# A change to a kernel

A Trainium2 kernel in raw Bass. Each change is traced through the code before it is run; then its result is given, and at the end why.

## The inputs

From the reference program:

~~~python
D_MODEL = 1024
BATCH = 1
SEQ = 256
DEPTH = 4
N_MIXERS = 3
N_FOX_LAYERS = (DEPTH + 2) // 3
N_HGRN_LAYERS = (DEPTH + 1) // 3
N_CONV_LAYERS = DEPTH // 3
FOX_HEADS = 16
FOX_HEAD_DIM = D_MODEL // FOX_HEADS
FOX_BLOCK = 128
FOX_IN_WIDTH = 3 * D_MODEL + FOX_HEADS
FORGET_BIAS_INIT = 1.0
HGRN_EXPAND = 128
HGRN_HEADS = D_MODEL // HGRN_EXPAND
HGRN_KEY_DIM = HGRN_EXPAND
HGRN_VAL_DIM = D_MODEL // HGRN_HEADS
HGRN_KEY_WIDTH = HGRN_HEADS * HGRN_KEY_DIM
HGRN_VAL_WIDTH = HGRN_HEADS * HGRN_VAL_DIM
HGRN_IN_WIDTH = 2 * HGRN_KEY_WIDTH + 2 * HGRN_VAL_WIDTH
HGRN_CHUNK = 64
CONV_WIDTH = 3
N_GROUPS = 4
EXPERTS_PER_GROUP = 8
N_EXPERTS = N_GROUPS * EXPERTS_PER_GROUP
TOP_K = 2
EXPERT_DIM = 256
DEEPNORM_ALPHA = (2 * DEPTH) ** 0.25
DEEPNORM_BETA = (8 * DEPTH) ** -0.25
LN_EPS = 1e-5
RMS_EPS = 1e-6
kernel_name = 'hybrid_fox_hgrn2_shortconv_hmoe_deepnorm'
_drawn_inputs = setup_inputs
def setup_inputs(seed: int = 0) -> dict:
    key = jax.random.key(seed)
    ks = jax.random.split(key, 22)
    d = D_MODEL
    return {
        'x': _normal(ks[0], (BATCH, SEQ, d), 1.0),
        'ln_mix_g': 1.0 + _normal(ks[1], (DEPTH, d), 0.02),
        'ln_mix_b': _normal(ks[2], (DEPTH, d), 0.02),
        'ln_ffn_g': 1.0 + _normal(ks[3], (DEPTH, d), 0.02),
        'ln_ffn_b': _normal(ks[4], (DEPTH, d), 0.02),
        'fox_w_in': _normal(ks[5], (N_FOX_LAYERS, d, FOX_IN_WIDTH), d ** -0.5),
        'fox_b_f': FORGET_BIAS_INIT + _normal(ks[6], (N_FOX_LAYERS, FOX_HEADS), 0.1),
        'fox_w_out': _normal(ks[7], (N_FOX_LAYERS, d, d), d ** -0.5 * DEEPNORM_BETA),
        'hgrn_w_in': _normal(ks[8], (N_HGRN_LAYERS, d, HGRN_IN_WIDTH), d ** -0.5),
        'hgrn_lb_logits': _normal(ks[9], (DEPTH, HGRN_KEY_WIDTH), 0.1),
        'hgrn_norm_g': 1.0 + _normal(ks[10], (N_HGRN_LAYERS, HGRN_VAL_DIM), 0.02),
        'hgrn_w_out': _normal(ks[11], (N_HGRN_LAYERS, HGRN_VAL_WIDTH, d), HGRN_VAL_WIDTH ** -0.5 * DEEPNORM_BETA),
        'conv_w_in': _normal(ks[12], (N_CONV_LAYERS, d, 3 * d), d ** -0.5),
        'conv_w': _normal(ks[13], (N_CONV_LAYERS, CONV_WIDTH, d), CONV_WIDTH ** -0.5),
        'conv_w_out': _normal(ks[14], (N_CONV_LAYERS, d, d), d ** -0.5 * DEEPNORM_BETA),
        'moe_w_group': _normal(ks[15], (DEPTH, d, N_GROUPS), d ** -0.5),
        'moe_b_group': _normal(ks[16], (DEPTH, N_GROUPS), 0.01),
        'moe_w_expert': _normal(ks[17], (DEPTH, d, N_EXPERTS), d ** -0.5),
        'moe_b_expert': _normal(ks[18], (DEPTH, N_EXPERTS), 0.01),
        'moe_w_gate': _normal(ks[19], (DEPTH, N_EXPERTS, d, EXPERT_DIM), d ** -0.5),
        'moe_w_up': _normal(ks[20], (DEPTH, N_EXPERTS, d, EXPERT_DIM), d ** -0.5),
        'moe_w_down': _normal(ks[21], (DEPTH, N_EXPERTS, EXPERT_DIM, d), EXPERT_DIM ** -0.5 * DEEPNORM_BETA),
    }
def setup_inputs(seed=0):
    import zlib
    import numpy as np
    out = dict(_drawn_inputs(seed))
    spreads = {}
    factors = {'fox_b_f': 3.877,
     'hgrn_lb_logits': 6.402,
     'hgrn_norm_g': 7.12,
     'moe_b_group': 8.0,
     'moe_b_expert': 8.0}
    for name, (base, spread) in spreads.items():
        noise = np.random.default_rng([zlib.crc32(name.encode()), seed]).standard_normal(out[name].shape)
        drawn = base * np.exp(spread * noise) if base else spread * noise
        out[name] = __import__('jax').numpy.asarray(drawn.astype(out[name].dtype))
    for name, factor in factors.items():
        out[name] = (out[name] * factor).astype(out[name].dtype)
    return out
~~~

## The kernel

This version passes the check below. Parts that the changes do not touch are left out, as marked.

~~~python
import math
from contextlib import ExitStack
import numpy as np
import concourse.bass as bass
from concourse import mybir
F32 = mybir.dt.float32
I32 = mybir.dt.int32
ACT = mybir.ActivationFunctionType
ALU = mybir.AluOpType
AX = mybir.AxisListType.X
P = 128
D = 1024
KD = D // P
T = 256
TC = T // P
DEPTH = 4
HEADS, HD = 16, 64
HH, HK = 8, 128
CW = 3
NG, EG = 4, 8
NE = NG * EG
ED = 256
FC = ED // P
HB = 512
NH = D // HB
# ... lines 26 to 28 left out
QE = 4
W = P // QE
NQ = NE // QE
NW = T // W
GU = 4
QU = GU + FC
# ... lines 35 to 37 left out
EARLY = 3
FIRST_EARLY = QU - EARLY
WINDOW_LIMIT = W
MORE = (NW - 1) * NQ
FREE = 1
KINDS = [layer % 3 for layer in range(DEPTH)]
IN_UNITS = {0: 6, 1: 8, 2: 6}
HGRN_ORDER = [2, 3, 0, 1, 4, 5, 6, 7]
MIX_UNITS = {k: n + NH for k, n in IN_UNITS.items()}
MIX_BASE = [sum(MIX_UNITS[k] for k in KINDS[:l]) + (NQ * QU - EARLY) * l for l in range(DEPTH)]
MOE_BASE = [MIX_BASE[l] + MIX_UNITS[KINDS[l]] for l in range(DEPTH)]
LEVELS = [64, 32, 16, 8, 4, 2, 1]
NL = len(LEVELS) + 1
def constants():
    i, j = np.arange(P)[:, None], np.arange(P)[None, :]
    parts = {
# ... lines 54 to 60 stand in the diff
    for m in LEVELS:
        block_i, block_j = i // (2 * m), j // (2 * m)
        mid = block_j * 2 * m + m
        later = (j >= mid) & (i >= mid) & (i <= j)
        earlier = (j < mid) & (i > j) & (i < mid)
# ... lines 66 to 70 left out
    at, n = {}, 0
    for name, a in parts.items():
        at[name] = (n, n + a.shape[1])
        n += a.shape[1]
    return np.concatenate([np.asarray(a, np.float32) for a in parts.values()], 1), at
CONST, CONST_AT = constants()
EARLY_AT = 6160
O_AT = EARLY_AT + UNIT
class Fills:
    def __init__(self):
        self.no, self.bank, self.drainer, self.count = {}, {}, {}, {}
        self.of = {"A": 0, "V": 0}
        self.user, self.before = {}, {}
    def add(self, key, bank, drainer):
        self.no[key] = len(self.no) + 1
        self.bank[key], self.drainer[key] = bank, drainer
        self.of[drainer] += 1
        self.count[key] = self.of[drainer]
        self.before[key] = self.user.get(bank)
        self.user[bank] = key
    def mark(self, name, banks):
        self.before[name] = [self.user[b] for b in banks if b in self.user]
def plan():
    f = Fills()
    turn = [0]
    def rot(n, base=0):
        turn[0] += 1
        return base + turn[0] % n
    def transposed_x(j):
# ... lines 100 to 111 stand in the diff
            f.add(("cum", l), rot(8), "V")
            for h in range(NH):
                for c in range(TC):
                    f.add(("v", l, h, c), rot(8), "A")
            for h in range(HEADS + 3):
                if h < HEADS:
                    f.add(("S", l, h), rot(8), "V")
                if 2 <= h < HEADS + 2:
                    f.add(("PT", l, h - 2), rot(8), "A")
# ... lines 121 to 132 stand in the diff
                for half in range(2):
                    f.add(("kT", l, c, half), rot(8), "A")
            for name in "ig":
                for h in range(NH):
                    for c in range(TC):
                        f.add((name, l, h, c), rot(8), "A")
            for h in range(HH + 2):
# ... lines 140 to 143 left out
                if 1 <= h <= HH:
                    f.add(("X", l, h - 1), rot(8), "A")
                    for c in range(TC):
                        for b in range(2):
                            f.add(("sc", l, h - 1, c, b), rot(8), "V")
                if h >= 2:
# ... lines 150 to 156 stand in the diff
                for half in range(2):
                    f.add(("oT", l, c, half), rot(4), "AV"[half])
        f.mark(("z banks", l), range(4, 8))
        transposed_x(2 * l)
# ... lines 161 to 168 stand in the diff
    with ExitStack() as ctx:
        def sb(name, shape, dt=F32):
            return ctx.enter_context(nc.sbuf_tensor(name, shape, dt))
        def sem(name):
# ... lines 173 to 175 left out
        xT = sb("xT", [P, KD, T])
        affine = sb("affine", [P, 2, D])
        const = sb("const", [P, CONST.shape[1]])
        work = sb("work", [P, EARLY_AT + EARLY * UNIT])
# ... lines 180 to 184 left out
        most = sb("most", [P, DEPTH], I32)
        psum = ctx.enter_context(nc.psum_tensor("psum", [P, 8, HB], F32))
# ... lines 187 to 189 left out
        alpha_i, causal, iota, rev = (table(n) for n in ("alpha", "causal", "iota", "rev"))
# ... lines 191 to 206 left out
        lf_t = region(work, O_AT + 544, [TC, HEADS])
        lf_z = region(work, O_AT + 576, [TC, HEADS])
# ... lines 209 to 217 left out
        fg = region(work, 4096, [TC, D])
# ... lines 219 to 243 left out
        ve = region(small, 28, [TC])
        lnv = region(small, 30, [TC])
        rstd = region(small, 32, [TC])
# ... lines 247 to 261 left out
        cmax = region(small, 236, [1])
# ... lines 263 to 267 left out
        picked = region(work, 5120, [TC, NE])
        gates = region(work, 5184, [TC, NE])
        rank = region(work, 5248, [TC, NE])
# ... lines 271 to 274 left out
        const_in, x_in, b_in, w_r_in, wf_in, taps_in, lb_in, cum_in, norm_in = (
# ... lines 276 to 280 left out
        bank_filled = sem("bank_filled")
        drained_by = {"A": sem("drained_act"), "V": sem("drained_dve")}
        x_ready, z_ready = sem("x_ready"), sem("z_ready")
        var_ready, seed_ready = sem("var_ready"), sem("seed_ready")
        ones_set = sem("ones_set")
        dve_step, act_step = sem("dve_step"), sem("act_step")
        lfz_ready, lfe_ready, lf_ready = sem("lfz_ready"), sem("lfe_ready"), sem("lf_ready")
        nmax_ready, p_ready = sem("nmax_ready"), sem("p_ready")
        fg_ready, log_ready = sem("fg_ready"), sem("log_ready")
# ... lines 290 to 294 left out
        dge_ready, ege_ready, picked_ready, most_ready = (sem(n) for n in ("dge_ready", "ege_ready", "picked_ready", "most_ready"))
# ... lines 296 to 306 left out
        def drained(key):
            return drained_by[FILLS.drainer[key]], FILLS.count[key]
        def bank(key, n=HB, at=0):
            return psum[:, FILLS.bank[key], at:at + n]
        def landed(n):
            return unit_in[n % RING], 32 * (n // RING + 1)
        def slot(n):
            return ring[:, n % RING, :]
# ... lines 315 to 337 left out
        def _(sp):
# ... lines 339 to 356 left out
            def quad_unit(l, e0, u, to, into):
                if u < GU:
                    dst = to.rearrange("p (t e k) -> p t e k", t=2, e=QE)
                    step = KD // GU * ED
# ... lines 361 to 413 left out
        def _(pool):
# ... lines 415 to 428 left out
            for l in range(DEPTH):
# ... lines 430 to 449 left out
                elif kind == 1:
                    for h in range(HH):
                        pool.wait_ge(*drained(("E", l, h, TC - 1, 1)))
# ... lines 453 to 457 left out
                        nc.gpsimd.tensor_tensor(e, e, kT[:, h, 0:P], ALU.mult).then_inc(kd_ready, 1)
# ... lines 459 to 462 left out
        def _(pe):
# ... lines 464 to 466 left out
            def free(key):
                before = FILLS.before[key]
                for b in before if isinstance(before, list) else [before] if before else []:
                    pe.wait_ge(*drained(b))
            def transposes(key, parts):
                free(key)
                for i, t in enumerate(parts):
                    last = nc.tensor.transpose(bank(key, P, i * P), t, ident)
                last.then_inc(bank_filled, 1)
# ... lines 476 to 483 stand in the diff
                    for half in range(2):
                        transposes(("xT", j, c, half), [xk[:, 4 * half + i, :] for i in range(4)])
            def wait_xT(j, c=TC - 1):
                pe.wait_ge(*drained(("xT", j, c, 0)))
                pe.wait_ge(*drained(("xT", j, c, 1)))
            def weights_unit(l, n, name, m0):
                pe.wait_ge(*landed(n))
                w = slot(n).rearrange("p (k c) -> p k c", k=KD)
                for m in range(2):
                    key = (name, l, m0 + m)
                    free(key)
                    for s in range(2):
                        at = (2 * m + s) * P
                        for k in range(KD):
# ... lines 498 to 507 stand in the diff
                        last = nc.tensor.matmul(bank(key), xT[:, k, c * P:(c + 1) * P], w[:, k, :],
                                                start=(k == 0), stop=(k == KD - 1))
                    last.then_inc(bank_filled, 1)
            def residual(chunks=range(TC)):
                for c in chunks:
                    for h in range(NH):
                        nc.tensor.matmul(psum[:, 4 + NH * c + h, :], alpha_i, x[:, c, h * HB:(h + 1) * HB],
                                         start=True, stop=False, skip_group_check=True)
            def output_projection(l, lhs):
                for h in range(NH):
                    n = MOE_BASE[l] - NH + h
                    pe.wait_ge(*landed(n))
                    w = slot(n).rearrange("p (k c) -> p k c", k=KD)
                    for c in range(TC):
                        for k in range(KD):
                            last = nc.tensor.matmul(psum[:, 4 + NH * c + h, :], lhs[:, k, c * P:(c + 1) * P], w[:, k, :],
                                                    start=False, stop=(k == KD - 1), skip_group_check=True)
                        if h == NH - 1:
                            last.then_inc(z_ready, 1)
                    if h == 0:
                        last.then_inc(half_ready, 1)
            def o_transposes(l, ready):
                for c in range(TC):
                    pe.wait_ge(*ready(c))
                    for half in range(2):
                        transposes(("oT", l, c, half),
# ... lines 534 to 541 stand in the diff
                for c in range(TC):
                    for k in range(KD):
                        last = nc.tensor.matmul(bank(key, HEADS, c * HEADS), xT[:, k, c * P:(c + 1) * P], wf[:, k, :],
                                                start=(k == 0), stop=(k == KD - 1))
                last.then_inc(bank_filled, 1)
# ... lines 547 to 554 left out
                nc.tensor.matmul(psum[0:HEADS, FILLS.bank[key], P:T], lf[:, 1, :], tri,
                                 start=False, stop=True).then_inc(bank_filled, 1)
                for m in range(2):
                    tokens_unit(l, base + 4 + m, "v", m)
                pe.wait_ge(*drained(("q", l, 3)))
                pe.wait_ge(*drained(("k", l, 3)))
                pe.wait_ge(*drained(("v", l, 1, 1)))
                pe.wait_ge(cum_in, 32 * (j + 1))
                for h in range(HEADS + 3):
                    if h < HEADS:
# ... lines 565 to 567 left out
                        nc.tensor.matmul(bank(key, T, P), qa[0:66, h, P:T], ka[0:66, h, :],
                                         start=True, stop=True).then_inc(bank_filled, 1)
                    if 2 <= h < HEADS + 2:
# ... lines 571 to 574 left out
                        for i in range(3):
                            last = nc.tensor.transpose(bank(key, P, i * P), sm[:, g % 3, i * P:(i + 1) * P], ident)
                        last.then_inc(bank_filled, 1)
                    if h >= 3:
# ... lines 579 to 581 left out
                        pe.wait_ge(*drained(("PT", l, g)))
                        pair = slice((g // 2) * P, (g // 2 + 1) * P)
                        nc.tensor.matmul(bank(key, P), pT[:, g % 2, 0:P], v_sb[:, 0, pair], start=True, stop=True)
                        nc.tensor.matmul(bank(key, P, P), pT[:, g % 2, P:T], v_sb[:, 0, pair], start=True, stop=False)
                        nc.tensor.matmul(bank(key, P, P), pT[:, g % 2, T:3 * P], v_sb[:, 1, pair],
                                         start=False, stop=True).then_inc(bank_filled, 1)
                o_transposes(l, lambda c: drained(("O", l, HEADS - 1)))
                free(("z banks", l))
                residual()
# ... lines 591 to 598 stand in the diff
                    for s, name in enumerate(("lb", "omlb")):
# ... lines 600 to 607 stand in the diff
                    for half in range(2):
                        pe.wait_ge(fg_ready, TC * half + c + 1)
                        transposes(("kT", l, c, half),
                                   [fg[:, c, (4 * half + i) * P:(4 * half + i + 1) * P] for i in range(4)])
                for m in range(2):
                    tokens_unit(l, base + 4 + m, "i", m)
                for m in range(2):
                    tokens_unit(l, base + 6 + m, "g", m)
                pe.wait_ge(*drained(("q", l, 3)))
                pe.wait_ge(log_ready, 4)
                pe.wait_ge(*drained(("i", l, 1, 1)))
                for h in range(HH + 2):
                    if h < HH:
                        for c in range(TC):
                            for b in range(2):
# ... lines 623 to 625 left out
                                if b == 0 or c == 0:
                                    last = nc.tensor.matmul(bank(key), lfh, spans[:, b * HB:(b + 1) * HB], start=True, stop=True)
                                else:
                                    nc.tensor.matmul(bank(key, 3 * P), lfh, spans[:, HB:HB + 3 * P], start=True, stop=True)
                                    last = nc.tensor.matmul(bank(key, P, 3 * P), lfh, tri, start=True, stop=True)
                                last.then_inc(bank_filled, 1)
                    if 1 <= h <= HH:
# ... lines 633 to 639 left out
                        for c in range(TC):
                            for b in range(2):
                                key = ("sc", l, g, c, b)
                                free(key)
                                for i in range(4):
# ... lines 645 to 648 left out
                                    last = nc.tensor.matmul(bank(key, P, i * P), kk, qq, start=True, stop=True)
                                last.then_inc(bank_filled, 1)
                    if h >= 2:
# ... lines 652 to 654 left out
                        pe.wait_ge(*drained(("X", l, g)))
# ... lines 656 to 659 left out
                        nc.tensor.matmul(bank(key, P, P), scT[:, g % 2, 1, :], ih[1],
                                         start=False, stop=True).then_inc(bank_filled, 1)
                o_transposes(l, lambda c: (on_ready, c + 1))
                free(("z banks", l))
                residual()
                pe.wait_ge(*drained(("oT", l, 1, 0)))
                pe.wait_ge(*drained(("oT", l, 1, 1)))
                output_projection(l, xT)
# ... lines 668 to 674 stand in the diff
                pe.wait_ge(y_conv, 4)
                output_projection(l, yT)
            def gather(sems, n, par, half):
                pe.wait_ge(sems["sel_ready"], n + 1)
                pe.wait_ge(sems["xw_ready"], n * 2 + (half + FREE))
                for i in range(4):
                    for c in range(TC):
                        xk = x[:, c, :].rearrange("p (m k) -> p k m", k=KD)[:, 4 * half + i, :]
                        last = nc.tensor.matmul(psum[:, 1, i * P:(i + 1) * P], xk, sel[:, par, c, :],
                                                start=(c == 0), stop=(c == TC - 1))
                last.then_inc(sems["gathered"], 1)
            def quad(sems, n, par, slots, ahead, last_quad):
                pe.wait_ge(sems["h_ready"], n + FREE)
                for u in range(GU):
# ... lines 689 to 692 left out
                    for kk in range(KD // GU):
                        k = u * (KD // GU) + kk
                        for e in range(QE):
                            rows = slice(W * e, W * (e + 1))
                            last = nc.tensor.matmul(psum[rows, 0, :].rearrange("p (t f) -> p t f", t=2),
                                                    xw[:, par, k, rows], w[:, e, kk],
                                                    start=(k == 0), stop=(k == KD - 1))
                    last.then_inc(sems["unit_used"], 1)
# ... lines 701 to 706 left out
                for c in range(TC):
                    last = nc.tensor.transpose(psum[:, 3, (FC + c) * P:(FC + c + 1) * P], selg[:, par, c, :], ident)
# ... lines 709 to 713 left out
                for h in range(NH):
                    pe.wait_ge(*slots[GU + h][1])
                    w = slots[GU + h][0].rearrange("p (e j c) -> p e j c", e=QE, j=FC)
                    for j in range(FC):
                        for e in range(QE):
                            rows = slice(W * e, W * (e + 1))
                            last = nc.tensor.matmul(psum[rows, 2 + h, :], hT[:, j, rows], w[:, e, j],
# ... lines 721 to 723 left out
                    for c in range(TC):
                        last = nc.tensor.matmul(psum[:, 4 + NH * c + h, :], hT[:, FC + c, :], y_sb[:, h * HB:(h + 1) * HB],
                                                start=False, stop=last_quad, skip_group_check=True)
                        if last_quad and sems is first and h == NH - 1:
                            last.then_inc(z_ready, 1)
                    if last_quad and sems is first and h == 0:
                        last.then_inc(half_ready, 1)
                if sems is more:
                    last.then_inc(more["combined"], 1)
# ... lines 733 to 745 left out
            def experts_more(l, runs):
                with pe.Fori(0, NW - 1) as w:
                    with pe.Fori(0, NQ) as q:
                        n = runs * MORE + w * NQ + q
                        gather(more, n, 0, 0)
# ... lines 751 to 760 stand in the diff
                    hgrn(l)
                else:
                    convolution(l)
                pe.wait_ge(w_r_in, 32 * (l + 1))
                for c in range(TC):
                    x_transposes(2 * l, [c])
# ... lines 767 to 769 left out
                    for k in range(KD):
                        last = nc.tensor.matmul(bank(("logits", l), NG + NE, c * 64), xT[:, k, c * P:(c + 1) * P],
                                                w_router[:, k, :], start=(k == 0), stop=(k == KD - 1))
                    if c == TC - 1:
                        last.then_inc(bank_filled, 1)
# ... lines 775 to 778 left out
                nc.tensor.matmul(bank(key, NE), strict, picked[:, 0, :], start=True, stop=True)
                nc.tensor.matmul(bank(key, NE, NE), ones, picked[:, 0, :], start=True, stop=False)
                nc.tensor.matmul(bank(key, NE, NE), strict, picked[:, 1, :], start=False, stop=True)
                nc.tensor.matmul(bank(key, NE, 2 * NE), ones, picked[:, 0, :], start=True, stop=False)
                nc.tensor.matmul(bank(key, NE, 2 * NE), ones, picked[:, 1, :], start=False, stop=True).then_inc(bank_filled, 1)
# ... lines 784 to 791 stand in the diff
            def step(ins):
                steps[0] += 1
                ins.then_inc(act_step, 1)
                act.wait_ge(act_step, steps[0])
# ... lines 796 to 803 stand in the diff
                            drain(key, xT[:, 4 * half:4 * half + 4, c * P:(c + 1) * P],
                                  bank(key).rearrange("p (k t) -> p k t", k=4))
            def o_drains(l):
                for c in range(TC):
                    key = ("oT", l, c, 0)
                    drain(key, xT[:, 0:4, c * P:(c + 1) * P], bank(key).rearrange("p (k t) -> p k t", k=4))
            def inverse_roots(of, mid, to, ready, n, done):
                act.wait_ge(ready, n)
                step(nc.scalar.activation(mid, of, ACT.Ln))
# ... lines 813 to 824 stand in the diff
                    for s in range(2):
                        ins = nc.scalar.activation(qa[0:HD, 4 * m + s:4 * m + s + 3:2, :],
# ... lines 827 to 832 stand in the diff
                for h in range(NH):
                    for c in range(TC):
                        drain(("v", l, h, c), v_sb[:, c, h * HB:(h + 1) * HB], bank(("v", l, h, c)))
                for h in range(HEADS + 2):
                    if h >= 2:
                        drain(("PT", l, h - 2), pT[:, h % 2, :], bank(("PT", l, h - 2), 3 * P))
                    if h < HEADS:
                        act.wait_ge(nmax_ready, j * HEADS + h + 1)
                        for c in range(TC):
                            cols = slice(0, P) if c == 0 else slice(P, 3 * P)
                            e = sm[:, h % 3, cols]
                            ins = nc.scalar.activation(e, e, ACT.Exp, scale=-1.0,
                                                       bias=nmax[:, h % 3, c:c + 1], accum_out=psums[:, h, c:c + 1])
                        ins.then_inc(p_ready, 1)
                o_drains(l)
            def hgrn(l):
                for h in range(NH):
                    for s, name in enumerate(("lb", "omlb")):
# ... lines 851 to 857 stand in the diff
                    for half in range(2):
                        key = ("kT", l, c, half)
                        drain(key, kT[:, 4 * half:4 * half + 4, c * P:(c + 1) * P],
                              bank(key).rearrange("p (k t) -> p k t", k=4), ACT.Copy, scale=-1.0, bias=1.0)
                        f = fg[:, c, half * HB:(half + 1) * HB]
                        nc.scalar.activation(f, f, ACT.Ln).then_inc(log_ready, 1)
                for name, to, func in (("i", i_sb, ACT.Copy), ("g", sg_sb, ACT.Silu)):
                    for h in range(NH):
                        for c in range(TC):
                            drain((name, l, h, c), to[:, c, h * HB:(h + 1) * HB], bank((name, l, h, c)), func)
                for h in range(HH + 2):
                    if h < HH:
                        for c in range(TC):
                            for b in range(2):
                                key = ("E", l, h, c, b)
                                drain(key, qk[:, h % 2, c, 4 * b:4 * b + 4, :],
                                      bank(key).rearrange("p (i t) -> p i t", i=4), ACT.Exp)
                    if 1 <= h <= HH:
                        drain(("X", l, h - 1), scT[:, (h - 1) % 2, 2, :], bank(("X", l, h - 1), P))
                    if h >= 2:
                        g = h - 2
                        act.wait_ge(*filled(("pv", l, g)))
                        act.wait_ge(ssq_ready, g)
                        for c in range(TC):
                            ins = nc.scalar.activation(square[:, c, :], bank(("pv", l, g), P, c * P), ACT.Square,
                                                       accum_out=ssq[:, c, g:g + 1])
                        ins.then_inc(ssq_ready, 1)
                inverse_roots(ssq, ssq_t, rms, ssqe_ready, 1, rms_seed)
                o_drains(l)
# ... lines 887 to 891 left out
            def tokens(sems, n, par, half):
                act.wait_ge(sems["gathered"], n * 2 + half + 1)
                nc.scalar.activation(xw[:, par, 4 * half:4 * half + 4, :], psum[:, 1, :].rearrange("p (k s) -> p k s", k=4),
                                     ACT.Copy).then_inc(sems["xw_ready"], 1)
            def quad(sems, n, par, ahead):
# ... lines 897 to 902 left out
                nc.scalar.activation(y_sb[:, HB:D], psum[:, 3, :], ACT.Copy).then_inc(sems["y1_ready"], 1)
# ... lines 904 to 914 left out
                        n = runs * MORE + w * NQ + q
                        tokens(more, n, 0, 0)
                        tokens(more, n, 0, 1)
                        quad(more, n, 0, False)
# ... lines 919 to 925 stand in the diff
            runs = 0
            for l in range(DEPTH):
                if KINDS[l] == 0:
                    attention(l, KINDS[:l].count(0))
                elif KINDS[l] == 1:
                    hgrn(l)
# ... lines 932 to 945 stand in the diff
            steps = [0]
            def step(ins):
                steps[0] += 1
                ins.then_inc(dve_step, 1)
                dve.wait_ge(dve_step, steps[0])
            def over(t, n):
                return t.unsqueeze(len(t.shape)).to_broadcast([*t.shape, n])
            def x_drains(j):
                key = ("xT", j, 1, 1)
                dve.wait_ge(*filled(key))
                v.tensor_copy(xT[:, 4:8, P:T], bank(key).rearrange("p (k t) -> p k t", k=4)).then_inc(drained_by["V"], 1)
            def o_drains(l):
                for c in range(TC):
                    key = ("oT", l, c, 1)
                    dve.wait_ge(*filled(key))
                    v.tensor_copy(xT[:, 4:8, c * P:(c + 1) * P],
                                  bank(key).rearrange("p (k t) -> p k t", k=4)).then_inc(drained_by["V"], 1)
# ... lines 963 to 967 left out
            def norm(j):
                dve.wait_ge(affine_in, 32 * (j + 1))
                dve.wait_ge(half_ready, j + 1)
                for c in range(TC):
                    v.bn_stats(stats[:, c, 0, :], psum[:, 4 + NH * c, :])
                for c in range(TC):
                    dve.wait_ge(z_ready, TC * j + c + 1)
                    z = [psum[:, 4 + NH * c + h, :] for h in range(NH)]
                    step(v.bn_stats(stats[:, c, 1, :], z[1]))
                    step(v.bn_aggr(mv[:, c, :], stats[:, c, :, :]))
                    v.tensor_scalar(ve[:, c:c + 1], mv[:, c, 1:2], LN_EPS, None, ALU.add).then_inc(var_ready, 1)
                    for h in range(NH):
                        ins = v.scalar_tensor_tensor(out=x[:, c, h * HB:(h + 1) * HB], in0=z[h], scalar=mv[:, c, 0:1],
                                                     in1=affine[:, 0, h * HB:(h + 1) * HB], op0=ALU.subtract, op1=ALU.mult)
                    step(ins)
                    dve.wait_ge(seed_ready, TC * j + c + 1)
                    refine(rstd[:, c:c + 1], ve[:, c:c + 1], nt[:, c:c + 1])
                    v.scalar_tensor_tensor(out=x[:, c, :], in0=x[:, c, :], scalar=rstd[:, c:c + 1], in1=affine[:, 1, :],
                                           op0=ALU.mult, op1=ALU.add).then_inc(x_ready, 1)
            def attention(l, j):
# ... lines 988 to 1008 left out
                v.tensor_scalar(cum[0:HEADS, 1, :], c16, -1.0, None, ALU.mult).then_inc(drained_by["V"], 1)
                if l == 0:
                    lower_bounds()
                for h in range(HEADS + 3):
# ... lines 1013 to 1018 left out
                        v.tensor_tensor(s, causal, bank(key, 3 * P), ALU.subtract).then_inc(drained_by["V"], 1)
# ... lines 1020 to 1022 left out
                    if h >= 3:
# ... lines 1024 to 1031 left out
                        ins.then_inc(drained_by["V"], 1)
                o_drains(l)
            def lower_bounds():
# ... lines 1035 to 1042 left out
                step(v.tensor_reduce(lb_m, lb_e[:, 1:l + 1, :].rearrange("p r k -> p k r"), AX, ALU.add))
                step(v.tensor_tensor(lb_v[:, 0, :], lb_m, lb_s, ALU.mult))
                step(v.tensor_scalar(lb_v[:, 1, :], lb_v[:, 0, :], -1.0, 1.0, ALU.mult, ALU.add))
            def hgrn(l):
                for s in range(2):
                    v.tensor_tensor(lb_diag[:, s].rearrange("p k m -> p (k m)").rearrange("p (m k) -> p m k", k=KD),
                                    over(ident, KD), lb_v[:, s, :].unsqueeze(1).to_broadcast([P, P, KD]),
                                    ALU.mult).then_inc(diag_ready, 1)
                for h in range(NH):
                    for c in range(TC):
                        f, cols = fg[:, c, h * HB:(h + 1) * HB], slice(h * HB, (h + 1) * HB)
                        dve.wait_ge(*drained(("fg", l, h, c)))
                        step(v.tensor_tensor(f, f, lbs[:, 1, cols], ALU.mult))
                        v.tensor_tensor(f, f, lbs[:, 0, cols], ALU.add).then_inc(fg_ready, 1)
                dve.wait_ge(norm_in, 16)
                for h in range(NH):
                    for c in range(TC):
                        g = sg_sb[:, c, h * HB:(h + 1) * HB].rearrange("p (h v) -> p h v", v=HK)
                        dve.wait_ge(*drained(("g", l, h, c)))
                        v.tensor_tensor(g, g, norm_g.unsqueeze(1).to_broadcast([P, 4, HK]), ALU.mult).then_inc(sg_ready, 1)
                dve.wait_ge(sg_ready, 4)
                for h in range(HH + 2):
                    if h < HH:
                        dve.wait_ge(*drained(("E", l, h, TC - 1, 1)))
# ... lines 1067 to 1071 left out
                        v.tensor_tensor(e, e, qT[:, h, P:T], ALU.mult).then_inc(qd_ready, 1)
# ... lines 1073 to 1102 left out
            def convolution(l):
                dve.wait_ge(taps_in, 16 * CW)
                dve.wait_ge(pad_set, 1)
                for m in range(4):
# ... lines 1107 to 1114 left out
                    for w in range(CW):
                        for k in (2 * m, 2 * m + 1):
# ... lines 1117 to 1119 left out
                            else:
                                ins = v.scalar_tensor_tensor(out=yT[:, k, :], in0=z, scalar=tap, in1=yT[:, k, :],
# ... lines 1122 to 1124 left out
            def first_best(*searches):
                for part in range(5):
                    for of, n, largest, at, ranks, onehot in searches:
                        if part == 0:
                            ins = v.tensor_reduce(largest, of, AX, ALU.max)
                        elif part == 1:
                            ins = v.tensor_tensor(ranks, of, over(largest, n), ALU.is_equal)
                        elif part == 2:
                            back = rev[:, 0:n].unsqueeze(1).unsqueeze(1).to_broadcast([P, TC, of.shape[2], n])
                            ins = v.tensor_tensor(ranks, ranks, back, ALU.mult)
                        elif part == 3:
                            ins = v.tensor_reduce(at, ranks, AX, ALU.max)
                        else:
                            ins = v.tensor_tensor(onehot, ranks, over(at, n), ALU.is_equal)
# ... lines 1139 to 1141 left out
            def router(l):
# ... lines 1143 to 1146 left out
                v.tensor_tensor(lg, bank(key, P).rearrange("p (c e) -> p c e", c=TC)[:, :, 0:NG + NE],
                                b_router[:, l, :].unsqueeze(1).to_broadcast([P, TC, NG + NE]), ALU.add).then_inc(drained_by["V"], 1)
                dve.wait_ge(*drained(key))
# ... lines 1150 to 1158 left out
                v.tensor_tensor(picked, a1, a2, ALU.add).then_inc(picked_ready, 1)
                step(v.tensor_tensor(m2, m2, og, ALU.mult))
                v.tensor_reduce(dge[:, :, NG], m2, AX, ALU.add).then_inc(dge_ready, 1)
                dve.wait_ge(ege_ready, l + 1)
                step(v.tensor_reduce(gsum, ege[:, :, 0:NG], AX, ALU.add))
                step(v.scalar_tensor_tensor(out=den, in0=ege[:, :, NG], scalar=1.0, in1=gsum, op0=ALU.add, op1=ALU.mult))
                step(v.reciprocal(w1, den))
                step(v.tensor_tensor(w2, w1, ege[:, :, NG], ALU.mult))
                v.tensor_tensor(a1, a1, over(w1, NE), ALU.mult)
                step(v.tensor_tensor(a2, a2, over(w2, NE), ALU.mult))
# ... lines 1169 to 1180 stand in the diff
                s = sel[:, par].rearrange("p c (e w) -> p c e w", e=QE)
                g = selg[:, par].rearrange("p c (e w) -> p c e w", e=QE)
                v.tensor_tensor(s, over(rank[:, :, bass.ds(e0, QE)], W),
                                iota.unsqueeze(1).unsqueeze(1).to_broadcast([P, TC, QE, W]),
                                ALU.is_equal).then_inc(sems["sel_made"], 1)
                dve.wait_ge(sems["sel_made"], n + 1)
                v.tensor_tensor(g, s, over(gates[:, :, bass.ds(e0, QE)], W), ALU.mult).then_inc(sems["sel_ready"], 1)
            def quad(sems, n, ahead):
# ... lines 1189 to 1191 left out
                v.tensor_tensor(h_sb, silu_g, psum[:, 0, ED:2 * ED], ALU.mult).then_inc(sems["h_ready"], 1)
                dve.wait_ge(sems["hT_filled"], n + (1 + FREE))
                v.tensor_copy(hT, psum[:, 3, :].rearrange("p (i s) -> p i s", i=FC + TC)).then_inc(sems["hT_ready"], 1)
                dve.wait_ge(sems["unit_used"], n * QU + (GU + 1 + spare(sems)))
                v.tensor_copy(y_sb[:, 0:HB], psum[:, 2, :]).then_inc(sems["y0_ready"], 1)
# ... lines 1197 to 1202 stand in the diff
                             lambda: select(first, i * 2 + (n0 + par + 1), i * (2 * QE) + (par + 1) * QE, 1 - par))
                for par in range(2):
                    q = NQ - 2 + par
                    quad(first, n0 + q, (lambda: select(first, n0 + q + 1, (q + 1) * QE, 1 - par)) if par == 0 else None)
            def experts_more(l, runs):
                dve.wait_ge(z_ready, TC * (2 * l + 2))
                with dve.Fori(0, NW - 1) as w:
                    v.tensor_scalar(rank, rank, float(-W), None, ALU.add).then_inc(more["shifted"], 1)
# ... lines 1211 to 1219 left out
            x_drains(-1)
# ... lines 1221 to 1251 left out
~~~

## The check

Each version is built for the chip and then run in the instruction-level simulator with its race detector on. The run must end, and the outputs must be finite and agree with the reference within bounds. A version can fail by a data race, a semaphore race, a deadlock, NaN or inf, wrong values, a read of memory that it has not written, or a refusal by the build. The simulator fills memory that was never written with NaN and refuses most reads of bytes that still belong to an earlier tile.

## Change 1, to the kernel above

~~~diff
--- before.py
+++ after.py
@@ -54,7 +54,7 @@
         "tri": i <= j, "ones": np.ones((P, P)), "strict": i < j,
         "alpha": np.eye(P) * ALPHA,
         "causal": np.concatenate([(j > i) * BIG, np.zeros((P, P)), (j > i) * BIG], 1),
-        "iota": np.broadcast_to(np.arange(W), (P, W)),
+        "iota": np.broadcast_to(1 + np.arange(W), (P, W)),
         "rev": np.broadcast_to(EG - np.arange(EG), (P, EG)),
     }
     spans, masks = [], []
@@ -100,12 +100,26 @@
         for c in range(TC):
             for half in range(2):
                 f.add(("xT", j, c, half), rot(4), "V" if (c, half) == (1, 1) else "A")
-    transposed_x(-1)
+    def start(l):
+        j = 2 * l - 1
+        for c in range(TC):
+            for half in range(2):
+                f.add(("xT", j, c, half), half, "V" if (c, half) == (1, 1) else "A")
+            if KINDS[l] == 1:
+                if c:
+                    for h in range(NH):
+                        f.add(("lb", l, h), rot(4, 4), "A")
+                        f.add(("omlb", l, h), rot(4, 4), "A")
+                f.add(("fg", l, 0, c), 2 + c, "A")
+        if KINDS[l] != 1:
+            for m in range(2):
+                f.add(({0: "q", 2: "b"}[KINDS[l]], l, m), 2 + m, "A")
     for l in range(DEPTH):
         kind = KINDS[l]
+        start(l)
         if kind == 0:
             for name, drainer in (("q", "A"), ("k", "V")):
-                for m in range(4):
+                for m in range(2 if name == "q" else 0, 4):
                     f.add((name, l, m), rot(8), drainer)
                 if name == "q":
                     f.add(("f", l), rot(8), "V")
@@ -121,12 +135,8 @@
                 if h >= 3:
                     f.add(("O", l, h - 3), rot(8), "V")
         elif kind == 1:
-            for h in range(NH):
-                f.add(("lb", l, h), rot(8), "A")
-                f.add(("omlb", l, h), rot(8), "A")
-            for h in range(NH):
-                for c in range(TC):
-                    f.add(("fg", l, h, c), rot(8), "A")
+            for c in range(TC):
+                f.add(("fg", l, 1, c), rot(8), "A")
             for m in range(4):
                 f.add(("q", l, m), rot(8), "A")
             for c in range(TC):
@@ -150,7 +160,7 @@
                     f.add(("pv", l, h - 2), rot(8), "V")
         else:
             for name, drainer in (("b", "A"), ("c", "A"), ("h", "V")):
-                for m in range(4):
+                for m in range(2 if name == "b" else 0, 4):
                     f.add((name, l, m), rot(8), drainer)
         if kind != 2:
             for c in range(TC):
@@ -161,8 +171,6 @@
         f.add(("logits", l), rot(4), "V")
         f.add(("rank", l), rot(4), "V")
         f.mark(("moe banks", l), range(4))
-        if l < DEPTH - 1:
-            transposed_x(2 * l + 1)
     return f
 FILLS = plan()
 def build(nc, a, out):
@@ -476,8 +484,7 @@
             def x_transposes(j, chunks=range(TC)):
                 for c in chunks:
                     if j < 0:
-                        if c == 0:
-                            pe.wait_ge(x_in, 16)
+                        pe.wait_ge(x_in, 16)
                     else:
                         pe.wait_ge(x_ready, TC * j + c + 1)
                     xk = x[:, c, :].rearrange("p (m k) -> p k m", k=KD)
@@ -498,10 +505,24 @@
                             last = nc.tensor.matmul(bank(key, T, s * T), w[:, k, at:at + P], xT[:, k, :],
                                                     start=(k == 0), stop=(k == KD - 1))
                     last.then_inc(bank_filled, 1)
-            def tokens_unit(l, n, name, h):
+            def weights_unit_chunk(l, n, name, c):
                 pe.wait_ge(*landed(n))
                 w = slot(n).rearrange("p (k c) -> p k c", k=KD)
-                for c in range(TC):
+                for m in range(2):
+                    key = (name, l, m)
+                    if c == 0:
+                        free(key)
+                    for s in range(2):
+                        at = (2 * m + s) * P
+                        for k in range(KD):
+                            last = nc.tensor.matmul(bank(key, P, s * T + c * P), w[:, k, at:at + P], xT[:, k, c * P:(c + 1) * P],
+                                                    start=(k == 0), stop=(k == KD - 1))
+                    if c == TC - 1:
+                        last.then_inc(bank_filled, 1)
+            def tokens_unit(l, n, name, h, chunks=range(TC)):
+                pe.wait_ge(*landed(n))
+                w = slot(n).rearrange("p (k c) -> p k c", k=KD)
+                for c in chunks:
                     key = (name, l, h, c)
                     free(key)
                     for k in range(KD):
@@ -534,8 +555,7 @@
                                    [o_sb[:, c, (4 * half + i) * P:(4 * half + i + 1) * P] for i in range(4)])
             def attention(l, j):
                 base = MIX_BASE[l]
-                for m in range(2):
-                    weights_unit(l, base + m, "q", 2 * m)
+                weights_unit(l, base + 1, "q", 2)
                 key = ("f", l)
                 free(key)
                 pe.wait_ge(wf_in, 32 * (j + 1))
@@ -591,8 +611,7 @@
                 pe.wait_ge(*drained(("oT", l, 1, 0)))
                 pe.wait_ge(*drained(("oT", l, 1, 1)))
                 output_projection(l, xT)
-            def hgrn(l):
-                base = MIX_BASE[l]
+            def lower_bound_rows(l):
                 pe.wait_ge(diag_ready, 2)
                 flat = lb_diag.rearrange("p s m k -> p s (m k)")
                 for h in range(NH):
@@ -600,8 +619,9 @@
                         free((name, l, h))
                         nc.tensor.matmul(bank((name, l, h)), ones, flat[:, s, h * HB:(h + 1) * HB],
                                          start=True, stop=True).then_inc(bank_filled, 1)
-                for m in range(2):
-                    tokens_unit(l, base + m, "fg", m)
+            def hgrn(l):
+                base = MIX_BASE[l]
+                tokens_unit(l, base + 1, "fg", 1)
                 for m in range(2):
                     weights_unit(l, base + 2 + m, "q", 2 * m)
                 for c in range(TC):
@@ -668,7 +688,7 @@
             def convolution(l):
                 base = MIX_BASE[l]
                 for i, name in enumerate("bch"):
-                    for m in range(2):
+                    for m in range(0 if i else 1, 2):
                         weights_unit(l, base + 2 * i + m, name, 2 * m)
                 free(("z banks", l))
                 residual()
@@ -751,10 +771,17 @@
                         gather(more, n, 0, 1)
                         at = [(MOE_BASE[l] + u) % RING for u in range(QU)]
                         quad(more, n, 0, [(ring[:, s, :], (more_in[s], n * 32 + 32)) for s in at], False, True)
-            x_transposes(-1)
             runs = 0
             for l in range(DEPTH):
-                wait_xT(2 * l - 1)
+                for c in range(TC):
+                    x_transposes(2 * l - 1, [c])
+                    wait_xT(2 * l - 1, c)
+                    if KINDS[l] == 1:
+                        if c == TC - 1:
+                            lower_bound_rows(l)
+                        tokens_unit(l, MIX_BASE[l], "fg", 0, [c])
+                    else:
+                        weights_unit_chunk(l, MIX_BASE[l], {0: "q", 2: "b"}[KINDS[l]], c)
                 if KINDS[l] == 0:
                     attention(l, KINDS[:l].count(0))
                 elif KINDS[l] == 1:
@@ -784,8 +811,6 @@
                 free(("moe banks", l))
                 experts(l)
                 runs = more_path(pe, l, runs, experts_more)
-                if l < DEPTH - 1:
-                    x_transposes(2 * l + 1)
         @block.scalar
         def _(act):
             steps = [0]
@@ -796,8 +821,8 @@
             def drain(key, dst, src, func=ACT.Copy, **kw):
                 act.wait_ge(*filled(key))
                 nc.scalar.activation(dst, src, func, **kw).then_inc(drained_by["A"], 1)
-            def x_drains(j):
-                for c in range(TC):
+            def x_drains(j, chunks):
+                for c in chunks:
                     for half in range(2):
                         key = ("xT", j, c, half)
                         if FILLS.drainer[key] == "A":
@@ -813,12 +838,15 @@
                 nc.scalar.activation(to, mid, ACT.Exp, scale=-0.5).then_inc(done, 1)
             def norm(j):
                 for c in range(TC):
-                    inverse_roots(ve[:, c:c + 1], lnv[:, c:c + 1], rstd[:, c:c + 1], var_ready, TC * j + c + 1, seed_ready)
+                    if j >= 0:
+                        inverse_roots(ve[:, c:c + 1], lnv[:, c:c + 1], rstd[:, c:c + 1], var_ready, TC * j + c + 1, seed_ready)
+                    if j < 2 * DEPTH - 1:
+                        if c and j % 2 and KINDS[(j + 1) // 2] == 1:
+                            forget_gates((j + 1) // 2, 0, 0)
+                        x_drains(j, [c])
+            def forget_gates(l, h, c):
+                drain(("fg", l, h, c), fg[:, c, h * HB:(h + 1) * HB], bank(("fg", l, h, c)), ACT.Sigmoid)
             def attention(l, j):
-                act.wait_ge(lfz_ready, j + 1)
-                step(nc.scalar.activation(lf_t, lf_z, ACT.Abs))
-                step(nc.scalar.activation(lf_t, lf_t, ACT.Exp, scale=-1.0))
-                nc.scalar.activation(lf_t, lf_t, ACT.Ln, bias=1.0).then_inc(lfe_ready, 1)
                 for m in range(4):
                     key = ("q", l, m)
                     act.wait_ge(*filled(key))
@@ -827,6 +855,10 @@
                                                    psum[HD * s:HD * (s + 1), FILLS.bank[key], :].rearrange("p (m t) -> p m t", m=2),
                                                    ACT.Copy, scale=HD ** -0.5)
                     ins.then_inc(drained_by["A"], 1)
+                act.wait_ge(lfz_ready, j + 1)
+                step(nc.scalar.activation(lf_t, lf_z, ACT.Abs))
+                step(nc.scalar.activation(lf_t, lf_t, ACT.Exp, scale=-1.0))
+                nc.scalar.activation(lf_t, lf_t, ACT.Ln, bias=1.0).then_inc(lfe_ready, 1)
                 if l == 0:
                     act.wait_ge(lbx_ready, 1)
                     nc.scalar.activation(lb_e, lb_e, ACT.Exp).then_inc(lbe_ready, 1)
@@ -851,7 +883,8 @@
                         drain((name, l, h), lbs[:, s, h * HB:(h + 1) * HB], bank((name, l, h)))
                 for h in range(NH):
                     for c in range(TC):
-                        drain(("fg", l, h, c), fg[:, c, h * HB:(h + 1) * HB], bank(("fg", l, h, c)), ACT.Sigmoid)
+                        if (h, c) != (0, 0):
+                            forget_gates(l, h, c)
                 for m in range(4):
                     drain(("q", l, m), qT[:, 2 * m:2 * m + 2, :], bank(("q", l, m)).rearrange("p (m t) -> p m t", m=2))
                 for c in range(TC):
@@ -919,7 +952,7 @@
             for sems in (first, more):
                 act.sem_inc(sems["xw_ready"], FREE)
                 act.sem_inc(sems["y1_ready"], FREE)
-            x_drains(-1)
+            norm(-1)
             act.wait_ge(*landed(0))
             tables = CONST_AT["ident"][0]
             act.dma_start(const[:, 0:tables], a["const"][:, 0:tables]).then_inc(tables_in, 16)
@@ -932,14 +965,11 @@
                 else:
                     convolution(l)
                 norm(2 * l)
-                x_drains(2 * l)
                 act.wait_ge(dge_ready, l + 1)
                 nc.scalar.activation(ege, dge, ACT.Exp).then_inc(ege_ready, 1)
                 experts(l)
                 runs = more_path(act, l, runs, experts_more)
                 norm(2 * l + 1)
-                if l < DEPTH - 1:
-                    x_drains(2 * l + 1)
         @block.vector
         def _(dve):
             v = nc.vector
@@ -1169,12 +1199,10 @@
                 step(v.tensor_tensor(gates, a1, a2, ALU.add))
                 key = ("rank", l)
                 dve.wait_ge(*filled(key))
-                step(v.tensor_reduce(cmax, bank(key, NE, 2 * NE), AX, ALU.max))
-                v.tensor_scalar(most[:, l:l + 1], cmax, float(WINDOW_LIMIT), None, ALU.is_gt).then_inc(most_ready, 1)
                 v.scalar_tensor_tensor(out=rank, in0=bank(key, TC * NE).rearrange("p (c e) -> p c e", c=TC), scalar=1.0,
-                                       in1=picked, op0=ALU.add, op1=ALU.mult).then_inc(drained_by["V"], 1)
+                                       in1=picked, op0=ALU.add, op1=ALU.mult)
+                v.tensor_reduce(cmax, bank(key, NE, 2 * NE), AX, ALU.max).then_inc(drained_by["V"], 1)
                 dve.wait_ge(*drained(key))
-                step(v.tensor_scalar(rank, rank, -1.0, None, ALU.add))
             def select(sems, n, e0, par):
                 if sems is first:
                     dve.wait_ge(sems["hT_filled"], n + (FREE - 1))
@@ -1197,6 +1225,7 @@
             def experts(l):
                 n0 = l * NQ
                 select(first, n0, 0, 0)
+                v.tensor_scalar(most[:, l:l + 1], cmax, float(WINDOW_LIMIT), None, ALU.is_gt).then_inc(most_ready, 1)
                 with dve.Fori(0, NQ // 2 - 1) as i:
                     for par in range(2):
                         quad(first, i * 2 + (n0 + par),
~~~

### Trace

1. Hunks in order.
- `iota` becomes 1..W.
- `plan`: `transposed_x(-1)` goes. `start(l)` puts `xT` in banks 0/1, `fg(l,0,c)` or two `q`/`b` fills in banks 2/3, and `lb`/`omlb` in banks 4-7 at c=1. The layer body drops those keys.
- PE: the `x_in` wait comes on each chunk. `weights_unit_chunk` is new, `tokens_unit` takes `chunks`, and `lower_bound_rows` is split from `hgrn`. The layer loop interleaves transposes with the first unit.
- ACT: `norm` takes over the `x_drains` and, at c=1 before an HGRN layer, `forget_gates(l,0,0)`. The `lf` chain moves behind the `q` drains.
- DVE: `cmax` moves after `rank`, the -1 step goes, and `most` moves behind the first `select`.

2. Rank shift. An unpicked entry was 0-1 = -1 against iota 0..31; it is now 0 against 1..32. A picked entry of position p was p and is now p+1, matched by iota p+1. In the more path `rank` falls by 32 a trip: position 32 is 33, then 1, and matches; an unpicked 0 goes to -32. The values agree.
`rank` is now written without an increment; the following `tensor_reduce(cmax, ...).then_inc(drained_by["V"], 1)` carries it, and `dve.wait_ge(*drained(key))` waits for that later instruction of the same in-order queue before `select`. `cmax` is covered by that same wait before `most` reads it. One `most_ready` increment per layer remains. This closes.

3. Do fill numbers match PE order? Layer 0: plan xT(0,0), xT(0,1), xT(1,0), xT(1,1), q0, q1. PE: four transposes with chunk-0 matmuls between them that do not increment, then at c=1 `if c == TC - 1: last.then_inc(bank_filled, 1)` for m=0 and m=1. Same order. Layer 1: xT(0,0), xT(0,1), fg(0,0), xT(1,0), xT(1,1), lb0, omlb0, lb1, omlb1, fg(0,1); PE does exactly this, with `lower_bound_rows` before `tokens_unit` at c=1. Layer 2 is like layer 0 with `b`.

4. Do ACT drain counts match? Layer 1: `norm(1)` drains xT(0,0), xT(0,1), then fg(0,0), then xT(1,0); `hgrn` then drains lb0, omlb0, lb1, omlb1, fg(0,1), fg(1,0), fg(1,1). The plan's "A" order is the same. So, with B the count of xT(1,0), fg(0,0) is B-1, lb0 is B+1, omlb0 is B+2, and fg(0,1) is B+5. The number for fg(0,0) now lies below that of omlb0, which matters in step 8.

5. Banks. Can bank 2 still be read by the experts when `fg(l,0,0)` or chunk 0 of `q` is written? PE first waits `x_ready` for chunk 0, which follows `z_ready` and, on the more path, `more["combined"]`; these follow combines that consumed `y_sb`, hence both copies out of banks 2 and 3. Banks 4-7 for `lb`/`omlb`: used only after x_ready for chunk 1, when `norm` has read every z. Bank 0 for xT(1,0) waits on xT(0,0) by `free`. In `weights_unit_chunk` each group ends before the next `start`; PSUM's page says clearing bits leaves data, and nothing later accumulates there. Closed.

6. Deadlock around the interleaving? PE at c=1 of layer 1 needs x_ready chunk 1, which needs `seed_ready` from ACT. ACT has chunk 0's drains before that; their fills need only x_ready chunk 0, already produced. Then `inverse_roots` for chunk 1, then fg(0,0), which PE issues before the chunk-1 transposes. `diag_ready` comes from DVE after its xT(1,1) drain, which PE fills first. For j=-1 the roots are skipped, and `KINDS[0]` is 0, so no gate is drained. For j=7 no xT is drained. The `lf` move: q drains need only the q fills, issued before `f`. No cycle.

7. Early write of fg(0,0). `fg` sits at work 4096; chunk 0, half 0 is 4096..4607, while `picked`, `gates` and `rank` start at 5120. By the time of that fill PE has issued every expert matmul in front of it. The place of `lb_diag` and of `lbs` is in left-out lines, so overlap with either is not judged.

8. Who now orders `lbs` before its reader? The unchanged DVE `hgrn` reads:
`dve.wait_ge(*drained(("fg", l, h, c)))`
`step(v.tensor_tensor(f, f, lbs[:, 1, cols], ALU.mult))`
and then `lbs[:, 0, cols]`. Its only wait in front is on the fg drain. Before the change the plan counted lb0, omlb0, lb1, omlb1 ahead of every fg, so the wait for fg(0,0) implied all four drains into `lbs`. Now, at h=0, c=0, it waits for B-1, while `drain((name, l, h), lbs[:, s, ...])` for lb0 and omlb0 makes B+1 and B+2.
Could an earlier wait cover it? DVE's previous steps are `x_drains`, waiting for a fill, and two diag products that only increment. None waits for an ACT count of B+1.
Timing: PE starts the `lb` matmuls only after `pe.wait_ge(diag_ready, 2)`, which DVE's second diag product sends directly before this read. A matmul and an ACT copy must then follow, so the multiply will normally begin before `lbs[:, 1, 0:512]` exists.

9. Later trips. For (0,1) the wait is B+5, beyond both rows; (1,0) and (1,1) are later still. So only the first trip is exposed, with its two reads of `lbs[:, s, 0:512]`. HGRN occurs only at l=1, so it happens once, on every run.

10. Weighing. The certain fault is the unordered ACT write and DVE read of `lbs` in layer 1's first forget-gate trip. The race detector should name it. If `lbs` lies in bytes nothing wrote earlier, the same read could show as unwritten memory; its placement is unseen. Left to run, stale bounds would give wrong gates. The forecast is a data race.

Verdict before the run: it fails with a data race (chance of passing: 4 in 100).

### Result

The version failed with a data race.

~~~text
RaceCondition: Single-core race (core 0)
WRITE(work) without proper synchronization with prior op READ(work) which is DVE instruction #243, but this WRITE is only synchronized with DVE instructions through #241.
Prior Instruction I-7119 : DVE TensorTensor wait:S[dve_step]>=70 out=[dt.float32@work_set+4096:[[18448, 128], [1, 512]]] in=[dt.float32@work_set+4096:[[18448, 128], [1, 512]], dt.float32@work_set+10256:[[18448, 128], [1, 512]]] op=AluOpType.add  update:S[fg_ready]++1
Current Instruction I-5798 : ACT Activation wait:S[bank_filled]>=82 out=[dt.float32@work_set+10256:[[18448, 128], [1, 512]]] in=[dt.float32@psum_set+3584:[[4096, 128], [1, 512]], 0, 1, 0] func=ActivationFunctionType.Copy  update:S[drained_act]++1
~~~

## Trying a fix

Step 8 already found this. The prior read, DVE's `ALU.add` on `work_set+10256`, is the `lbs[:, 0, cols]` trip; the current write is ACT's Copy from bank 7 (`psum_set+3584`), the lb0 drain. DVE must wait for `omlb` of its own half too; keeping the early gate keeps the change.

~~~diff
--- before.py
+++ after.py
@@ -1083,4 +1083,5 @@
                         f, cols = fg[:, c, h * HB:(h + 1) * HB], slice(h * HB, (h + 1) * HB)
                         dve.wait_ge(*drained(("fg", l, h, c)))
+                        dve.wait_ge(*drained(("omlb", l, h)))
                         step(v.tensor_tensor(f, f, lbs[:, 1, cols], ALU.mult))
                         v.tensor_tensor(f, f, lbs[:, 0, cols], ALU.add).then_inc(fg_ready, 1)
~~~

The omlb0 count follows lb0's on the same ACT semaphore, so one added wait orders both rows before the multiply and the add; later trips already wait for more. Its drain needs only the diagonal products and xT drains that DVE issued before, so no cycle arises. Counts and space stay. The remaining risk is an overlap of the early gate with a left-out region, or a hidden fault in layers 2 and 3, which weighs modestly. Chance of passing: 87 in 100.

The patched version passed the check.

The run confirms the added wait as a cure; the patched version was not run on a chip. The early gate stays; its first multiply now waits for the bounds, and the other three trips' waits are redundant. One wait on `("omlb", l, 0)` before the loops would serve. The forecast's "needs only the diagonal products and xT drains that DVE issued before" is false: ACT drains three of the four xT fills, and PE first passes `pe.wait_ge(*landed(n))` for chunk 0.

## Why change 1 failed

Rule, from the code: a wait on an in-order drain count covers only the drains up to that count. In the passing kernel all four bound rows were counted before any fg, so the fg wait also protected the reads of `lbs`.

On a chip the result could be wrong: the architecture page of the Trainium skill calls unsynchronised access by engines a real hazard, and DVE could use bounds not yet written.

The trace in hindsight. Step 8 decided it, with step 4's counts, which recompute the same. The message reports the pair as the late write against the earlier read, the same missing order. Step 7 left the place of `lbs` open: it begins at 10256, clear of `fg` (4096 to 6143). Where `lb_diag` lies is still unseen. Step 10's alternative, unwritten memory, was not what the check reported first; what the gates would hold is not run. The patched version leaves what steps 2 to 5 cover untouched and adds one DVE wait to the waits that step 6 follows; its passing run agrees with these steps.

To carry over. When a drain is moved earlier in a counted in-order sequence, recheck every wait on its count for buffers that it had covered only because their drains came before it.
